# A change to a kernel

A Trainium2 kernel in raw Bass. Each change is traced through the code before it is run; then its result is given, and at the end why.

## The inputs

From the reference program:

~~~python
D_MODEL = 1024
BATCH = 1
SEQ = 512
DEPTH = 2
DEC_BATCH = 8
DEC_SEQ = 1
PAST_LEN = 1024
PAGE_SIZE = 128
SB_HEADS = 8
SB_HEAD_DIM = 64
D_SB = SB_HEADS * SB_HEAD_DIM
Q_BLOCK = 128
SB_BIAS_INIT = -7.0
POOL_WINDOWS = (2, 4, 8, 16)
N_POOL_GROUPS = len(POOL_WINDOWS)
D_POOL = D_MODEL // 2
POOL_GD = D_POOL // N_POOL_GROUPS
POOL_HIST = max(POOL_WINDOWS) - 1
D_CONV = D_MODEL
CONV_WIDTH = 31
CONV_HIST = CONV_WIDTH - 1
N_EXPERT_GROUPS = 4
EXPERTS_PER_GROUP = 4
N_EXPERTS = N_EXPERT_GROUPS * EXPERTS_PER_GROUP
TOP_K_IN_GROUP = 2
D_EXPERT = D_MODEL // 2
D_PLE = 256
N_AB_LAYERS = (DEPTH + 1) // 2
N_C_LAYERS = DEPTH // 2
EPS = 1e-6
kernel_name = 'stickbreak_pool_conformer_hmoe_decoder_step'
~~~

The reference program's inputs, by name, type and shape:

~~~text
x_prompt: float32 [1, 512, 1024]
x_sample: float32 [8, 1, 1024]
p_prompt: float32 [2, 1, 512, 256]
p_sample: float32 [2, 8, 1, 256]
cache_k: float32 [1, 80, 128, 8, 64]
cache_v: float32 [1, 80, 128, 8, 64]
state_pool: float32 [1, 8, 15, 512]
state_conv: float32 [1, 8, 30, 1024]
page_table: int32 [8, 8]
norm_mix: float32 [2, 1024]
norm_ffn: float32 [2, 1024]
norm_final: float32 [1024]
w_in_ab: float32 [1, 1024, 2048]
sb_bias: float32 [1, 8]
w_pool: float32 [1, 4, 128, 128]
pool_scale: float32 [1, 512]
w_out_ab: float32 [1, 1024, 1024]
w_in_c: float32 [1, 1024, 2048]
w_dw: float32 [1, 31, 1024]
b_dw: float32 [1, 1024]
ln_g_c: float32 [1, 1024]
ln_b_c: float32 [1, 1024]
w_out_c: float32 [1, 1024, 1024]
w_rg: float32 [2, 1024, 4]
b_rg: float32 [2, 4]
w_re: float32 [2, 1024, 16]
b_re: float32 [2, 16]
w_gate_e: float32 [2, 16, 1024, 512]
w_up_e: float32 [2, 16, 1024, 512]
w_down_e: float32 [2, 16, 512, 1024]
w_ple: float32 [2, 256, 1024]
w_ple_gate: float32 [2, 1024, 1024]
b_ple_gate: float32 [2, 1024]
g_ple_gate: float32 [2, 1024]
~~~

## The kernel

This version passes the check below. Parts that the changes do not touch are left out, as marked.

~~~python
from contextlib import ExitStack
import concourse.bass as bass
from concourse import mybir
ALU = mybir.AluOpType
ACT = mybir.ActivationFunctionType
F32 = mybir.dt.float32
R32 = mybir.dt.float32r
I32 = mybir.dt.int32
AX = mybir.AxisListType.X
P = 128
D = 1024
KT = D // P
TP, TS = 512, 8
T = TP + TS
# ... lines 15 to 17 left out
PAGES, PAGE = 8, 128
KEYS = 8
PIECES = 4
SUB = PAGE // KEYS
N_PHYS = 80
DPOOL, PW = 512, (2, 4, 8, 16)
HIST = 15
CW, CHIST = 31, 30
NG, NPG = 4, 4
NE = NG * NPG
F = 512
FT = F // P
DPLE = 256
EPS = 1e-6
CAP = 128
BLK = 5
EXTRA = (2 * T - 1) // CAP
UNUSED = float(1 << 20)
RING = 6
HU = 2048
# ... lines 38 to 44 stand in the diff
LOGIT_BUF = (0, 1, 2, 0, 1, 3, 2, 0)
LOGIT_FREE = (0, 0, 0, 2, 2, 0, 4, 4)
MULT = 1.0 / D
G_MIX, G_FFN, G_FIN, B_DW, LN_G, LN_B, B_PG, G_PG, P_SC = 0, 16, 32, 40, 48, 56, 64, 80, 96
N_PRM = 100
def unit_plan():
    units = [("w_in_ab", c) for c in (0, 1, 3, 2)]
    units += [("k", b) for b in range(TS)] + [("v", b) for b in range(TS)]
    units += [("w_out_ab", c) for c in range(2)]
    first_expert = []
    for layer in range(2):
        if layer:
            units += [("w_in_c", c) for c in (0, 2, 1, 3)] + [("w_out_c", c) for c in range(2)]
        first_expert.append(len(units))
        units += [("gate", layer, 0), ("up", layer, 0)]
        for e in range(1, NE):
            units += [("gate", layer, e), ("up", layer, e), ("down", layer, e - 1)]
        units += [("down", layer, NE - 1)]
        units += [("w_ple", layer), ("y", layer, 0), ("y", layer, 1), ("w_pg", layer, 0), ("w_pg", layer, 1)]
        units += [("gparts", layer, 0), ("glow", layer), ("gparts", layer, 1)]
# ... lines 65 to 78 left out
def dense_plan():
    order = [("x", i, "dve") for i in range(5)] + [("params", 0, "dve")]
    def norm(i):
        order.append(("norm", i, "act"))
    def moe(layer):
        order.append(("logits", layer, "act"))
        norm(1 if layer == 0 else 4)
        order.append(("turned", layer, "dve"))
        order.extend(("rows", (layer, i), "act") for i in range(NRT))
        order.append(("rank", layer, "dve"))
        order.append(("table", layer, "dve"))
        order.extend(("pT", (layer, i), "act") for i in range(2))
        for m in range(KT):
            order.append(("pvalue", (layer, m), "dve"))
            if m >= 4:
                order.append(("combine", (layer, m - 4), "dve"))
        order.append(("combine", (layer, 4), "dve"))
    def ple(layer):
        order.append(("pgate", (layer, 0), "dve"))
        norm(2 if layer == 0 else 5)
        order.extend(("pgate", (layer, m), "dve") for m in range(1, KT))
    norm(0)
    order += [("q", m, "act") for m in range(4)] + [("qrow", 0, "act")]
    order += [("k", m, "act") for m in range(4)] + [("krow", i, "act") for i in range(3)]
    order += [("u", m, "act") for m in range(4)] + [("srow", 0, "act"), ("urow", 0, "dve")]
    order += [("v", i, "act") for i in range(3)]
# ... lines 105 to 114 stand in the diff
        order += [("convp", m + 1, "act")] if m + 1 < KT else []
        order += [("conv", m, "act")]
    order += [("mean", 0, "act"), ("var", 0, "act")]
    order += [("woutc", m, "dve") for m in range(KT)]
    moe(1)
    ple(1)
    norm(6)
    order += [("y", i, "act") for i in range(5)]
    jobs, drains = {}, {"act": 0, "dve": 0}
    for n, (name, i, engine) in enumerate(order):
        drains[engine] += 1
        jobs[(name, i)] = (n, engine, drains[engine])
    return jobs
JOBS = dense_plan()
BY_NUMBER = sorted(JOBS.values())
def decoder_step(nc, a, out):
    with ExitStack() as ctx:
        def sb(name, shape, dt=F32):
            return ctx.enter_context(nc.sbuf_tensor(name, shape, dt))
        def sb_parts(name, shape):
# ... lines 135 to 148 left out
        hT = sb("hT", [P, KT, T])
        xnT, xnT_r = sb_parts("xnT", [P, KT, T])
        slots = [sb_parts(f"ring{i}", [P, 4096]) for i in range(RING)]
        sq = sb("sq", [P, 2, 528])
        rms = sb("rms", [P, T])
        rstd = sb("rstd", [P, T])
        ident = sb("ident", [P, P])
        tri = sb("tri", [P, P])
        before = sb("before", [P, P])
        ones = sb("ones", [P, P])
        prm = sb("prm", [P, N_PRM])
# ... lines 160 to 175 left out
        after = sb("after", [P, P])
        fold = sb("fold", [P, NG + NE])
        arena, arena_r = sb_parts("arena", [P, 16100])
# ... lines 179 to 208 left out
        zs3 = [zs[:, 0, :], zs[:, 1, :], xnT[:, 4:KT, :].rearrange("p k t -> p (k t)")[:, 0:1280],
               arena[:, 0:1280]]
        spare = [xnT[:].rearrange("p k t -> p (k t)")[:, 3360:4000], sq[:].rearrange("p a b -> p (a b)")[:, 0:640]]
# ... lines 212 to 282 left out
        ch_rows = shaped(arena[0:120, ar.at:ar.at + 2 * D], (2, D))
        diag = ar(PAIRS, P)
        csig = ar(2, T)
# ... lines 286 to 288 left out
        flat_x = xnT[:].rearrange("p k t -> p (k t)")
# ... lines 290 to 299 left out
        s_filled = sem("s_filled")
        s_drained = {"act": sem("s_drained_act"), "dve": sem("s_drained_dve")}
        s_dve = sem("s_dve")
# ... lines 303 to 306 left out
        s_xn = sem("s_xn")
# ... lines 308 to 347 left out
        s_cin, s_chs = sem("s_cin"), sem("s_chs")
        s_csig, s_cu = sem("s_csig"), sem("s_cu")
# ... lines 350 to 359 left out
        def fill_wait(pe, name, i):
            n = JOBS[(name, i)][0]
            if n >= 4:
                _, engine, count = BY_NUMBER[n - 4]
                pe.wait_ge(s_drained[engine], count)
            return slot(n)
        def drain_wait(eng, name, i):
            n = JOBS[(name, i)][0]
            eng.wait_ge(s_filled, n + 1)
            return slot(n)
# ... lines 370 to 379 left out
        def h_wait(eng, upd, k):
            if upd == "x":
                eng.wait_ge(s_drained["dve"], JOBS[("x", 4)][2])
            elif upd[:3] == "ple":
                eng.wait_ge(s_h, 8 * int(upd[3]) + k + 1)
            else:
                job = ("combine", (int(upd[3]), 4)) if upd[:3] == "moe" else (upd, k)
                eng.wait_ge(s_drained["dve"], JOBS[job][2])
# ... lines 388 to 393 left out
        def used_wait(eng, n):
# ... lines 395 to 404 left out
            else:
                last = {"w_in_ab": lambda c: ("qkvu"[c], 2 if c == 2 else 3), "w_out_ab": lambda c: ("wout", 4 * c + 3),
                        "w_in_c": lambda c: ("ca", 4 * (c % 2) + 3), "w_out_c": lambda c: ("woutc", 4 * c + 3),
# ... lines 408 to 528 left out
        def _(pool):
# ... lines 530 to 537 left out
            def link(ins):
                steps[0] += 1
                ins.then_inc(s_pool, 1)
                pool.wait_ge(s_pool, steps[0])
# ... lines 542 to 624 left out
            for layer in range(2):
# ... lines 626 to 708 left out
                if layer == 0:
                    pool.wait_ge(s_filled, JOBS[("combine", (layer, 4))][0] + 1)
                    hs = a["state_conv"][0].rearrange("(g b) r c -> g (b r) c", g=2)
                    for g in range(2):
                        pool.dma_start(ch_rows[:, g, :], hs[g]).then_inc(s_cin, 16)
                    h_wait(pool, "ple0", KT - 1)
# ... lines 715 to 720 left out
        def _(act):
            steps = [0]
            def link(ins):
                steps[0] += 1
                ins.then_inc(s_act, 1)
                act.wait_ge(s_act, steps[0])
            for name, row in (("norm_mix", G_MIX), ("norm_ffn", G_FFN), ("b_ple_gate", B_PG), ("g_ple_gate", G_PG)):
# ... lines 728 to 734 left out
            def copy_out(name, i, dst, src_of):
                s = drain_wait(act, name, i)
                nc.scalar.activation(dst, src_of(s), ACT.Copy).then_inc(s_drained["act"], 1)
            def halves(s):
                return s[:, :, 0:HALF]
            def square(q, k, src):
                if k >= 2:
                    act.wait_ge(s_sqadd, 8 * q + k - 1)
                nc.scalar.activation(sq[:, k % 2, 0:T], src[:, k, :], ACT.Square).then_inc(s_sq, 1)
            def norm(i, upd, squared=0):
                for k in range(squared, KT):
                    h_wait(act, upd, k)
                    square(i + (i > 3), k, hT)
                s = drain_wait(act, "norm", i)
                nc.scalar.activation(rms[:].rearrange("p (a b) -> p a b", a=2), halves(s), ACT.Sqrt,
                                     bias=eps[:], scale=MULT).then_inc(s_drained["act"], 1)
            act.wait_ge(s_const, 1)
            norm(0, "x")
            two = lambda t: t.rearrange("p (a b) -> p a b", a=2)
            for m in range(4):
                copy_out("q", m, two(qT[:, m, :]), halves)
            copy_out("qrow", 0, q_row[:, 0, :], lambda s: s[0:TS, 0, :])
            for m in range(4):
                copy_out("k", m, two(kT[:, m, :]), halves)
# ... lines 759 to 761 left out
            for m in range(4):
                copy_out("u", m, two(up[:, m, PAD:PAD + T]), halves)
# ... lines 764 to 775 left out
            for h in range(SBH):
                zb, eb = zs3[LOGIT_BUF[h]], ex[:, h % 2, :]
                act.wait_ge(s_zf, h + 1)
                if LOGIT_FREE[h]:
                    act.wait_ge(s_pv, LOGIT_FREE[h])
                nc.scalar.activation(zb, z, ACT.Identity, bias=sbb[:, h:h + 1], scale=DH ** -0.5).then_inc(s_zs, 1)
                act.wait_ge(s_ab, h + 1)
                link(nc.scalar.activation(eb, eb, ACT.Exp))
                nc.scalar.activation(eb, eb, ACT.Ln, bias=one[:], scale=1.0).then_inc(s_ln, 1)
                if h:
                    weights(h - 1)
                if h == 0:
                    act.wait_ge(s_za, 1)
                    link(nc.scalar.activation(flat(zl), flat(zl), ACT.Exp))
                    nc.scalar.activation(flat(zl), flat(zl), ACT.Ln, bias=one[:], scale=1.0).then_inc(s_zw, 1)
                if h == 1:
                    act.wait_ge(s_za, 2)
                    nc.scalar.activation(flat(zz), flat(zz), ACT.Exp).then_inc(s_zw, 1)
            weights(SBH - 1)
            act.wait_ge(s_vout, 32)
# ... lines 796 to 801 stand in the diff
                for k in range(KT):
                    h_wait(act, upd, k)
                    square(i + (i > 3), k, hT)
                    nc.scalar.activation(hg[:, k, :], hT[:, k, :], ACT.Copy,
                                         scale=prm[:, G_FFN + 8 * layer + k:G_FFN + 8 * layer + k + 1]).then_inc(s_hg, 1)
                copy_out("logits", layer, two(lparts), halves)
                s = drain_wait(act, "norm", i)
                nc.scalar.activation(rs[:, 22, 0:NRT], s[0:RT, 0, 0:NRT], ACT.Sqrt, bias=eps[0:RT, :], scale=MULT
                                     ).then_inc(s_drained["act"], 1)
                act.wait_ge(s_rtok, layer + 1)
                for i in range(NRT):
                    s = drain_wait(act, "rows", (layer, i))
                    par = i % 2
                    seen = (3 if par == 0 else 2) * layer + i // 2
                    if seen:
                        act.wait_ge(s_xr[par], 16 * seen)
                    nc.scalar.activation(xr[:, par, :].rearrange("p (a b) -> p a b", a=2), s[0:RT, :, :],
                                         ACT.Copy, scale=rs[:, 21, i:i + 1]).then_inc(s_drained["act"], 1)
                    act.wait_ge(s_drained["act"], JOBS[("rows", (layer, i))][2])
                    act.dma_start(x_rows[layer][i * RT:(i + 1) * RT, :], xr[:, par, :]).then_inc(s_xr[par], 16)
# ... lines 822 to 826 left out
                def high_part(hu0, j, free=True):
# ... lines 828 to 833 left out
                    nc.scalar.activation(high[hu0 % 4], unit(n)[:, at:at + HU], ACT.Copy).then_inc(s_hi, 1)
                def turn_tokens(e, base=NE * layer):
                    act.wait_ge(s_xtf, base + e + 1)
                    nc.scalar.activation(xgT_r, ps[:, 6:8, :].rearrange("p a (k c) -> p (a k) c", c=CAP),
                                         ACT.Copy).then_inc(s_xt, 1)
                def result(e, par, j, base=NE * layer):
# ... lines 840 to 842 left out
                    nc.scalar.activation(yo[:, par, :].rearrange("p (a b) -> p a b", a=2), ps[:, 2:4, :], ACT.Copy
                                         ).then_inc(s_y, 1)
                def expert_step(e0, j, last=False, base=NE * layer):
# ... lines 846 to 862 left out
                    nc.scalar.activation(hidT_r, ps[:, 4, :].rearrange("p (k c) -> p k c", c=CAP),
                                         ACT.Copy).then_inc(s_ht, 1)
# ... lines 865 to 884 left out
                with act.If(more > 0):
                    with act.Fori(0, EXTRA) as n:
                        column = act.value_load(extra[0:1, 0, bass.ds(n, 1)], min_val=0, max_val=NE * BLK - 1)
                        with act.If(column > 0):
                            act.wait_ge(o["xtf"], n + 1)
                            nc.scalar.activation(xgT, ps[:, 6:8, :].rearrange("p a (k c) -> p (a k) c", c=CAP),
                                                 ACT.Copy).then_inc(o["xt"], 1)
# ... lines 892 to 894 left out
                            nc.scalar.activation(hidT, ps[:, 4, :].rearrange("p (k c) -> p k c", c=CAP),
                                                 ACT.Copy).then_inc(o["ht"], 1)
                s = drain_wait(act, "pT", (layer, 0))
                nc.scalar.activation(pT[:, :, 0:TP], s, ACT.Copy).then_inc(s_drained["act"], 1)
                s = drain_wait(act, "pT", (layer, 1))
                nc.scalar.activation(pT[:, :, TP:T], s[:, 0, 0:16].rearrange("p (k c) -> p k c", k=2),
                                     ACT.Copy).then_inc(s_drained["act"], 1)
                def gate_high(q):
# ... lines 903 to 908 left out
                    nc.scalar.activation(hi, w, ACT.Copy).then_inc(s_whi, 1)
# ... lines 910 to 912 left out
                for i in range(4):
                    act.wait_ge(s_yg[i], 32 * (layer + 1))
                    nc.scalar.activation(y0[:, i * D:(i + 1) * D], y0[:, i * D:(i + 1) * D], ACT.Copy,
                                         scale=w128[:, 0, i:i + 1]).then_inc(s_ya, 1)
                act.wait_ge(s_yg[4], 16 * (layer + 1))
                nc.scalar.activation(y8[:, 0, :], y8[:, 0, :], ACT.Copy, scale=w8[:, 0:1]).then_inc(s_ya, 1)
                for k in range(KT):
                    h_wait(act, f"moe{layer}", k)
                    nc.scalar.activation(gx_hi[:, k, :], hT[:, k, 0:TP], ACT.Copy,
                                         scale=prm[:, G_PG + 8 * layer + k:G_PG + 8 * layer + k + 1]).then_inc(s_xhi, 1)
                    if k in (1, 2):
                        square(2 if layer == 0 else 6, k - 1, hT)
                for k in range(2, KT):
                    square(2 if layer == 0 else 6, k, hT)
                gate_high(1)
                act.wait_ge(s_gpf, 2 * layer + 1)
                s = slot(JOBS[("pgate", (layer, 0))][0])
                nc.scalar.activation(part, s[:, 1, :], ACT.Copy).then_inc(s_gpart, 1)
                norm(2 if layer == 0 else 5, f"moe{layer}", squared=KT)
                for m in range(KT):
                    if m == 4:
                        act.wait_ge(s_gpf, 2 * layer + 2)
                        s = slot(JOBS[("pgate", (layer, 4))][0])
                        nc.scalar.activation(part, s[:, 1, :], ACT.Copy).then_inc(s_gpart, 1)
                    act.wait_ge(s_drained["dve"], JOBS[("pgate", (layer, m))][2])
                    nc.scalar.activation(sig[:, m % 2, :], sig[:, m % 2, :], ACT.Sigmoid,
                                         bias=prm[:, B_PG + 8 * layer + m:B_PG + 8 * layer + m + 1]
                                         ).then_inc(s_gsig, 1)
                    if m in (1, 3):
                        gate_high(m // 2 + 2)
# ... lines 943 to 958 stand in the diff
                def pair_weights(m):
                    k = m - CONV_DVE
                    for r in range(PAIRS):
                        if k:
                            act.wait_ge(s_dused, PAIRS * (k - 1) + r + 1)
                        nc.scalar.activation(diag[:, r, 0:64], fold64, ACT.Copy, scale=wdw[:, m, 2 * r:2 * r + 1])
                        if r < PAIRS - 1:
                            nc.scalar.activation(diag[:, r, 64:P], fold64, ACT.Copy,
                                                 scale=wdw[:, m, 2 * r + 1:2 * r + 2]).then_inc(s_diag, 1)
                        else:
                            nc.scalar.activation(diag[:, r, 64:P], fold64, ACT.Copy, scale=0.0)
                            nc.scalar.activation(dlast[:, k, :], ident[:], ACT.Copy,
                                                 scale=wdw[:, m, CW - 1:CW]).then_inc(s_diag, 1)
                def pair_sums(m):
                    copy_out("convp", m, pairs[m % 2], lambda s: s)
                def folded(m):
                    s = drain_wait(act, "conv", m)
                    nc.scalar.activation(acc[:, m, 0:TP], s[:, 0, :], ACT.Identity,
                                         bias=prm[:, B_DW + m:B_DW + m + 1], scale=1.0).then_inc(s_drained["act"], 1)
# ... lines 978 to 985 left out
                s = drain_wait(act, "mean", 0)
                nc.scalar.activation(two(rms[:]), halves(s), ACT.Copy, scale=MULT).then_inc(s_drained["act"], 1)
                for k in range(KT):
                    act.wait_ge(s_xc, k + 1)
                    square(4, k, acc)
                s = drain_wait(act, "var", 0)
                nc.scalar.activation(two(rms[:]), halves(s), ACT.Sqrt, bias=eps[:], scale=MULT).then_inc(s_drained["act"], 1)
                for k in range(KT):
                    act.wait_ge(s_lnx, k + 1)
                    nc.scalar.activation(xnT[:, k, :], acc[:, k, :], ACT.Silu, bias=prm[:, LN_B + k:LN_B + k + 1],
                                         scale=prm[:, LN_G + k:LN_G + k + 1]).then_inc(s_silu, 1)
            for k in range(KT - 2, KT):
                h_wait(act, "ple1", k)
                square(7, k, hT)
                final_rows(k)
            s = drain_wait(act, "norm", 6)
            nc.scalar.activation(rms[:, 0:4], s[:, 0, 0:4], ACT.Sqrt, bias=eps[:], scale=MULT)
            nc.scalar.activation(rms[0:TS, 4:5], s[0:TS, 0, 4:5], ACT.Sqrt, bias=eps[0:TS, :], scale=MULT
                                 ).then_inc(s_drained["act"], 1)
            act.wait_ge(s_ytok, 1)
            for i in range(5):
                n = P if i < 4 else TS
                s = drain_wait(act, "y", i)
                nc.scalar.activation(y_tok[0:n, i, :].rearrange("p (a b) -> p a b", a=2), s[0:n, :, :], ACT.Copy,
                                     scale=rstd[0:n, i:i + 1]).then_inc(s_drained["act"], 1)
        @block.vector
        def _(dve):
            steps = [0]
            v = nc.vector
            def link(ins):
                steps[0] += 1
                ins.then_inc(s_dve, 1)
                dve.wait_ge(s_dve, steps[0])
            def halves(s):
                return s[:, :, 0:HALF]
            def two(t):
                return t.rearrange("p (a b) -> p a b", a=2)
            def add_square(q, k):
                if k:
                    dve.wait_ge(s_sq, 8 * q + k + 1)
                    if k >= 2:
                        dve.wait_ge(s_sqadd, 8 * q + k)
                    v.tensor_tensor(rstd[:], sq[:, 0, 0:T] if k == 1 else rstd[:], sq[:, k % 2, 0:T], ALU.add
                                    ).then_inc(s_sqadd, 2 if k == 1 else 1)
            def norm(i, upd, gain, added=0):
                for k in range(added, KT):
                    add_square(i + (i > 3), k)
                dve.wait_ge(s_drained["act"], JOBS[("norm", i)][2])
                link(v.reciprocal(rstd[:], rms[:]))
                for k in range(KT):
                    h_wait(dve, upd, k)
                    v.scalar_tensor_tensor(xnT[:, k, :], hT[:, k, :], prm[:, gain + k:gain + k + 1], rstd[:],
                                           ALU.mult, ALU.mult).then_inc(s_xn, 1)
# ... lines 1039 to 1043 left out
            for i in range(4):
                s = drain_wait(dve, "x", i)
                v.tensor_copy(hT[:, 2 * i:2 * i + 2, 0:TP], s).then_inc(s_drained["dve"], 1)
            s = drain_wait(dve, "x", 4)
            v.tensor_copy(hT[:, :, TP:T], s[:, 0, 0:KT * TS].rearrange("p (k c) -> p k c", k=KT)
                          ).then_inc(s_drained["dve"], 1)
            s = drain_wait(dve, "params", 0)
            v.tensor_copy(prm[:], s[:, 1, 0:N_PRM])
# ... lines 1052 to 1056 left out
            link(v.reciprocal(cfix[:], cfix[:]))
# ... lines 1058 to 1060 left out
            norm(0, "x", G_MIX)
# ... lines 1062 to 1071 left out
            def pool_group(g, w):
# ... lines 1073 to 1082 left out
                link(v.tensor_reduce(rstd[:, 8 * g:8 * g + 8], hist[:, g, :, HIST + 1 - w:], AX, ALU.add))
                link(v.scalar_tensor_tensor(up[:, g, PAD + TP:PAD + T], rstd[:, 8 * g:8 * g + 8], 1.0 / w,
# ... lines 1085 to 1087 left out
            s = drain_wait(dve, "urow", 0)
# ... lines 1089 to 1141 left out
            def attend_out(p):
                dve.wait_ge(s_pv, 2 * p + 2)
                v.tensor_copy(xnT[:, p, 0:TP], ps[:, 6, :]).then_inc(s_ot, 1)
# ... lines 1145 to 1163 left out
            for j in range(4):
                v.tensor_copy(xnT[0:64, j, TP:T], own[0:64, j, :, 2 * j])
                ins = v.tensor_copy(xnT[64:P, j, TP:T], own[64:P, j, :, 2 * j + 1])
            ins.then_inc(s_own, 1)
            for m in range(4):
                s = drain_wait(dve, "poolproj", m)
                v.tensor_scalar(two(xnT[:, 4 + m, :]), halves(s), prm[:, P_SC + m:P_SC + m + 1], None, ALU.mult
                                ).then_inc(s_drained["dve"], 1)
            def add_to_h(name, i, m):
                s = drain_wait(dve, name, i)
                v.tensor_tensor(two(hT[:, m, :]), two(hT[:, m, :]), halves(s), ALU.add).then_inc(s_drained["dve"], 1)
            def router_weights(layer):
                dve.wait_ge(s_rin, 64 * (layer + 1))
                link(v.memset(wrg, 0.0))
                gains = prm[:, G_FFN + 8 * layer:G_FFN + 8 * layer + KT]
                v.tensor_tensor(wrg[:, :, 0:20], wr, gains.unsqueeze(2).broadcast_to([P, KT, 20]), ALU.mult
                                ).then_inc(s_wrg, 1)
            for m in range(KT):
                add_to_h("wout", m, m)
                if m:
                    add_square(1, m - 1)
                if m == 4:
                    router_weights(0)
            add_square(1, KT - 1)
            for layer in range(2):
                dve.wait_ge(s_rc, layer + 1)
                b4 = lambda t: t.unsqueeze(2).broadcast_to([RT, NRT, 4])
                dve.wait_ge(s_drained["act"], JOBS[("norm", 1 if layer == 0 else 4)][2])
                link(v.reciprocal(rs[:, 21, 0:NRT], rs[:, 22, 0:NRT]))
                dve.sem_inc(s_rtok, 1)
                s = drain_wait(dve, "turned", layer)
# ... lines 1195 to 1226 left out
                s = drain_wait(dve, "rank", layer)
# ... lines 1228 to 1250 left out
                link(v.reciprocal(r5(18), r5(18)))
                link(v.tensor_scalar(r5(19), rs[:, 1, 0:NRT], 1.0, None, ALU.add))
                link(v.reciprocal(r5(19), r5(19)))
                link(v.tensor_tensor(wts[:, 0, :], r5(18), r5(19), ALU.mult))
                link(v.tensor_tensor(wts[:, 1, :], wts[:, 0, :], rs[:, 1, 0:NRT], ALU.mult))
                s = drain_wait(dve, "table", layer)
# ... lines 1257 to 1350 left out
                def gate_low_tokens(k):
                    dve.wait_ge(s_xhi, KT * layer + k + 1)
                    v.scalar_tensor_tensor(gate_low(layer)[:, k, :], hT[:, k, 0:TP],
                                           prm[:, G_PG + 8 * layer + k:G_PG + 8 * layer + k + 1],
                                           gx_hi[:, k, :].bitcast(F32), ALU.mult, ALU.subtract).then_inc(s_xn, 1)
                def gated(m):
# ... lines 1357 to 1359 left out
                    v.tensor_tensor(hT[:, m, :], hT[:, m, :], gv[:, m % 2, :], ALU.add).then_inc(s_h, 1)
                def add_block(i):
                    s = drain_wait(dve, "combine", (layer, i))
                    n = P if i < 4 else TS
                    h = hT[:, :, i * P:i * P + n]
# ... lines 1365 to 1367 left out
                for m in range(KT):
                    s = drain_wait(dve, "pvalue", (layer, m))
                    v.tensor_copy(two(gvp[:, m, :]), halves(s)).then_inc(s_drained["dve"], 1)
# ... lines 1371 to 1378 left out
                    gate_low_tokens(k)
                v.tensor_tensor(xs[:, :, 0:TS], hT[:, :, TP:T], prm[:, G_PG + 8 * layer:G_PG + 8 * layer + KT].unsqueeze(2)
                                .broadcast_to([P, KT, TS]), ALU.mult).then_inc(s_xs, 1)
                for k in range(1, KT):
                    add_square(2 if layer == 0 else 6, k)
                gate_low_half(1)
                dve.wait_ge(s_drained["act"], JOBS[("norm", 2 if layer == 0 else 5)][2])
                link(v.reciprocal(rgate, rms[:]))
                for m in range(KT):
                    s = drain_wait(dve, "pgate", (layer, m))
                    v.tensor_tensor(sig[:, m % 2, :], s.rearrange("p a b -> p (a b)")[:, 0:T], rgate, ALU.mult
                                    ).then_inc(s_drained["dve"], 1)
                    if m:
                        gated(m - 1)
                    if m in (2, 3):
                        gate_low_half(m)
                    if m >= 4:
                        add_square(3 if layer == 0 else 7, m - 4)
                gated(KT - 1)
# ... lines 1398 to 1405 stand in the diff
                        ins = v.tensor_copy(c3[:, :, 0:CHIST],
                                            s[:, k // 2, 240 * (k % 2):240 * (k % 2) + 240].rearrange(
                                                "p (b r) -> p b r", b=TS))
                    ins.then_inc(s_drained["dve"], 1)
                dve.wait_ge(s_cuz, 1)
                def taps(first, last):
                    for n in range(first, last):
                        m, c = n // CW, n % CW
                        x, tap, y = cu[:, m, c:c + TP], wdw[:, m, c:c + 1], acc[:, m, 0:TP]
                        if c == 0:
                            link(v.tensor_scalar(y, x, tap, prm[:, B_DW + m:B_DW + m + 1], ALU.mult, ALU.add))
                        else:
                            link(v.scalar_tensor_tensor(y, x, tap, y, ALU.mult, ALU.add))
                        if c == CW - 1:
                            dve.sem_inc(s_acc, 1)
                def sample_sums(m):
                    link(v.tensor_tensor(cprod.rearrange("p (b r) -> p b r", b=TS),
                                         chs[:, m, :].rearrange("p (b r) -> p b r", b=TS),
                                         wdw[:, m, :].unsqueeze(1).broadcast_to([P, TS, CW]), ALU.mult))
# ... lines 1425 to 1432 stand in the diff
                    c3 = chs[:, m, :].rearrange("p (b r) -> p b r", b=TS)
                    v.tensor_tensor(c3[:, :, CHIST], csig[:, m % 2, TP:T], s[:, 1, TP - HALF:HALF], ALU.mult
# ... lines 1435 to 1443 stand in the diff
                    v.tensor_tensor(acc[:, k, :], acc[:, k, :], rms[:], ALU.subtract).then_inc(s_xc, 1)
                dve.wait_ge(s_drained["act"], JOBS[("var", 0)][2])
                link(v.reciprocal(rstd[:], rms[:]))
                for k in range(KT):
                    v.tensor_tensor(acc[:, k, :], acc[:, k, :], rstd[:], ALU.mult).then_inc(s_lnx, 1)
                for m in range(KT):
                    add_to_h("woutc", m, m)
                    if m:
                        add_square(5, m - 1)
                    if m == 4:
                        router_weights(1)
                add_square(5, KT - 1)
            for k in range(KT - 3, KT):
                add_square(7, k)
            dve.wait_ge(s_drained["act"], JOBS[("norm", 6)][2])
            v.reciprocal(rstd[:, 0:4], rms[:, 0:4])
            v.reciprocal(rstd[0:TS, 4:5], rms[0:TS, 4:5]).then_inc(s_ytok, 1)
        @block.tensor
        def _(pe):
            mm = nc.tensor.matmul
            def tr(dst, src, n):
                return nc.tensor.transpose(dst, src, ident[0:n, 0:n])
            def filled(ins):
                ins.then_inc(s_filled, 1)
            xn_seen = [0]
            def xn_wait(k):
                pe.wait_ge(s_xn, 8 * xn_seen[0] + k + 1)
            sq_seen = [0]
            def square_sums(name, i):
                s = fill_wait(pe, name, i)
                pe.wait_ge(s_sqadd, 8 * (sq_seen[0] + 1))
                for half in range(2):
                    ins = mm(s[:, half, 0:HALF], ones[:], rstd[:, half * HALF:(half + 1) * HALF], start=True, stop=True)
                filled(ins)
                sq_seen[0] += 1
            def token_sums(i, rows, count):
                s = fill_wait(pe, "norm", i)
                pe.wait_ge(s_sqadd, 8 * (sq_seen[0] + 1))
                for n in range(count):
                    last = min(T, (n + 1) * rows)
                    ins = mm(s[0:last - n * rows, 0, n:n + 1], rstd[:, n * rows:last], ones[:, 0:1], start=True, stop=True)
                filled(ins)
                sq_seen[0] += 1
            def channels(name, i, w, n, src=xnT, wait=None):
                s = fill_wait(pe, name, i)
# ... lines 1489 to 1494 left out
                filled(ins)
            pe.wait_ge(s_const, 1)
            for i in range(4):
                pe.wait_ge(*((s_in, 16) if i < 2 else (s_rest, 32)))
                s = fill_wait(pe, "x", i)
                for k in range(2):
                    for t in range(4):
                        ins = tr(s[:, k, t * P:(t + 1) * P], x_tok[:, t, (2 * i + k) * P:(2 * i + k + 1) * P], P)
                filled(ins)
            s = fill_wait(pe, "x", 4)
            for k in range(KT):
                ins = tr(s[:, 0, k * TS:(k + 1) * TS], x_smp[:, k * P:(k + 1) * P], TS)
            filled(ins)
            s = fill_wait(pe, "params", 0)
            pe.wait_ge(s_in2, 16 * 12)
            tr(s[:, 1, 0:N_PRM], prm_rows, N_PRM)
            for k in range(KT):
                ins = tr(s[:, 1, 128 + k * CW:128 + (k + 1) * CW], dw_rows[:, k * P:(k + 1) * P], CW)
            filled(ins)
            square_sums("norm", 0)
# ... lines 1515 to 1520 left out
            s = fill_wait(pe, "qrow", 0)
            pe.wait_ge(s_drained["act"], JOBS[("q", 3)][2])
            for m in range(4):
                ins = tr(s[0:TS, 0, m * P:(m + 1) * P], qT[:, m, TP:T], P)
            filled(ins)
            project("k", 1)
            for i in range(3):
                s = fill_wait(pe, "krow", i)
                if not i:
                    pe.wait_ge(s_drained["act"], JOBS[("k", 3)][2])
                for b in range(2 if i < 2 else 1):
                    t = 2 * i + b
                    rows = P if t < 4 else TS
                    for m in range(4):
                        ins = tr(s[0:rows, b, m * P:(m + 1) * P], kT[:, m, t * P:t * P + rows], P)
                filled(ins)
            project("u", 3)
            s = fill_wait(pe, "srow", 0)
            pe.wait_ge(s_drained["act"], JOBS[("u", 3)][2])
            for m in range(4):
                ins = tr(s[0:TS, 0, m * P:(m + 1) * P], up[:, m, PAD + TP:PAD + T], P)
            filled(ins)
            s = fill_wait(pe, "urow", 0)
            pe.wait_ge(s_hist, 16)
            for m in range(4):
                tr(s[0:HIST, 0, m * P:(m + 1) * P], up[:, m, PAD + TP - HIST:PAD + TP], P)
                ins = tr(s[:, 1, m * 120:(m + 1) * 120], hist_rows[:, m * P:(m + 1) * P], 120)
            filled(ins)
            n = UNIT[("w_in_ab", 2)]
            unit_wait(pe, n)
            for i in range(3):
                s = fill_wait(pe, "v", i)
                for b in range(2 if i < 2 else 1):
                    t = 2 * i + b
                    rows = P if t < 4 else TS
                    for k in range(KT):
                        ins = mm(s[0:rows, b, :], xnT[:, k, t * P:t * P + rows], w_view(n)[:, k, :],
                                 start=(k == 0), stop=(k == KT - 1))
                filled(ins)
# ... lines 1560 to 1650 left out
            for layer in range(2):
                s = fill_wait(pe, "logits", layer)
                pe.wait_ge(s_wrg, layer + 1)
                for first in (0, 4):
                    h_wait(pe, "wout" if layer == 0 else "woutc", first + 3)
                    for half in range(2):
                        for k in range(first, first + 4):
                            g = 32 * (k % 4)
                            ins = mm(s[g:g + 32, half, 0:HALF], wrg[:, k, :], hT[:, k, half * HALF:(half + 1) * HALF],
                                     start=(first == 0), stop=(first == 4))
                filled(ins)
                token_sums(1 if layer == 0 else 4, RT, NRT)
                s = fill_wait(pe, "turned", layer)
# ... lines 1664 to 1666 left out
                filled(ins)
                for i in range(NRT):
                    s = fill_wait(pe, "rows", (layer, i))
                    pe.wait_ge(s_hg, KT * (layer + 1))
                    for k in range(KT):
                        ins = tr(s[0:RT, k // 4, (k % 4) * P:(k % 4 + 1) * P], hg[:, k, i * RT:(i + 1) * RT], P)
                    filled(ins)
                s = fill_wait(pe, "rank", layer)
# ... lines 1675 to 1680 left out
                filled(ins)
                s = fill_wait(pe, "table", layer)
# ... lines 1683 to 1685 left out
                filled(mm(s[0:1, 1, 0:1], ones[0:RT, 0:1], rs[:, 17, 0:1], start=True, stop=True))
                all_drained(pe, "table", layer)
                u0 = FIRST_EXPERT[layer]
                def turn_tokens(e, par, j, base=NE * layer):
# ... lines 1690 to 1692 left out
                    for k in range(KT):
                        ins = tr(ps[:, 6 + k // 4, (k % 4) * P:(k % 4 + 1) * P], xg[:, par, k * P:(k + 1) * P], P)
# ... lines 1695 to 1712 left out
                def turn_hidden(e, base=NE * layer):
# ... lines 1714 to 1716 left out
                    for k in range(FT):
                        ins = tr(ps[:, 4, k * P:(k + 1) * P], hid[:, k * P:(k + 1) * P], P)
# ... lines 1719 to 1755 left out
                with pe.If(more > 0):
# ... lines 1757 to 1759 left out
                    with pe.Fori(0, EXTRA) as n:
                        column = pe.value_load(extra[0:1, 0, bass.ds(n, 1)], min_val=0, max_val=NE * BLK - 1)
                        with pe.If(column > 0):
                            pe.wait_ge(o["xg"], 16 * n + 16)
                            for k in range(KT):
                                ins = tr(ps[:, 6 + k // 4, (k % 4) * P:(k % 4 + 1) * P], xg[:, 0, k * P:(k + 1) * P], P)
# ... lines 1766 to 1774 left out
                            for k in range(FT):
                                ins = tr(ps[:, 4, k * P:(k + 1) * P], hid[:, k * P:(k + 1) * P], P)
# ... lines 1777 to 1787 left out
                s = fill_wait(pe, "pT", (layer, 0))
                pe.wait_ge(s_pin[0], 16 * (layer + 1))
                for k in range(2):
                    for t in range(4):
                        ins = tr(s[:, k, t * P:(t + 1) * P], p_tok[:, t, k * P:(k + 1) * P], P)
                filled(ins)
                s = fill_wait(pe, "pT", (layer, 1))
                pe.wait_ge(s_pin[1], 16 * (layer + 1))
                for k in range(2):
                    ins = tr(s[:, 0, k * TS:(k + 1) * TS], p_smp[:, k * P:(k + 1) * P], TS)
                filled(ins)
# ... lines 1799 to 1802 left out
                def turn_rows(i):
                    s = fill_wait(pe, "combine", (layer, i))
                    pe.wait_ge(s_yc, NRT * layer + i + 1)
                    for d in range(KT):
                        if i < 4:
                            ins = tr(s[:, d // 4, (d % 4) * P:(d % 4 + 1) * P], y0[:, i * D + d * P:i * D + (d + 1) * P], P)
                        else:
                            ins = tr(s[:, 0, d * TS:(d + 1) * TS], y8[:, 0, d * P:(d + 1) * P], TS)
                    filled(ins)
# ... lines 1812 to 1816 left out
                def gate_products(m):
                    s = fill_wait(pe, "pgate", (layer, m))
# ... lines 1819 to 1829 left out
                    n = UNIT[("w_pg", layer, c)]
                    unit_wait(pe, n)
                    pe.wait_ge(s_xs, layer + 1)
                    for k in range(KT):
                        g = 32 * (k % 4)
                        ins = mm(s[g:g + 32, 1, :], xs[:, k, :], w_view(n)[:, k, :], start=(k < 4), stop=(k >= 4))
                    ins.then_inc(s_gpf, 1)
                def fold_samples(s, m):
                    pe.wait_ge(s_gpart, 2 * layer + m // 4 + 1)
                    filled(mm(s[:, 1, 0:TS], part[:, (m % 4) * P:(m % 4 + 1) * P], fold[:, 0:TS], start=True, stop=True))
                for c in range(2):
                    first = gate_products(4 * c)
                    gate_samples(first, c)
                    second = gate_products(4 * c + 1)
                    fold_samples(first, 4 * c)
                    if not c:
                        square_sums("norm", 2 if layer == 0 else 5)
                    fold_samples(second, 4 * c + 1)
                    for m in (4 * c + 2, 4 * c + 3):
                        fold_samples(gate_products(m), m)
# ... lines 1850 to 1871 stand in the diff
                for k in range(KT):
                    ins = tr(s[0:CHIST, k // 4, (k % 4) * P:(k % 4 + 1) * P], cu[:, k, TP:TP + CPAD], P)
                filled(ins)
                s = fill_wait(pe, "csrow", 0)
                for k in range(KT):
                    c3 = chs[:, k, :].rearrange("p (b r) -> p b r", b=TS)
                    ins = tr(s[0:TS, k // 4, (k % 4) * P:(k % 4 + 1) * P], c3[:, :, CHIST], P)
                filled(ins)
                def pair_products(m):
                    k = m - CONV_DVE
                    s = fill_wait(pe, "convp", m)
                    for r in range(PAIRS):
                        pe.wait_ge(s_diag, PAIRS * k + r + 1)
                        width = TP if r < PAIRS - 1 else TP - 1
                        for i in range(2):
                            rows = slice(64 * i, 64 * i + 64)
                            ins = mm(s[:, i, 0:width], diag[rows, r, :], cu[rows, m, 2 * r + 1:2 * r + 1 + width],
                                     start=(r == 0), stop=(r == PAIRS - 1))
                        ins.then_inc(s_dused, 1)
                    pe.wait_ge(s_dused, PAIRS * (k + 1))
                    pe.sem_inc(s_filled, 1)
                def fold_pairs(m):
                    s = fill_wait(pe, "conv", m)
# ... lines 1895 to 1900 left out
                    filled(mm(s[:, 0, 0:1], dlast[:, m - CONV_DVE, :], cu[:, m, CPAD:CPAD + 1], start=False, stop=True,
# ... lines 1902 to 1907 left out
                s = fill_wait(pe, "mean", 0)
# ... lines 1909 to 1917 left out
                filled(ins)
                s = fill_wait(pe, "var", 0)
# ... lines 1920 to 1934 left out
            for i in range(5):
                s = fill_wait(pe, "y", i)
                rows = P if i < 4 else TS
                for k in range(KT):
# ... lines 1939 to 1942 left out
                    ins = tr(s[0:rows, k // 4, (k % 4) * P:(k % 4 + 1) * P], xnT[:, k, i * P:i * P + rows], P)
                filled(ins)
# ... lines 1945 to 1968 left out
~~~

## The check

Each version is built for the chip and then run in the instruction-level simulator with its race detector on. The run must end, and the outputs must be finite and agree with the reference within bounds. A version can fail by a data race, a semaphore race, a deadlock, NaN or inf, wrong values, a read of memory that it has not written, or a refusal by the build. The simulator fills memory that was never written with NaN and refuses most reads of bytes that still belong to an earlier tile. The race detector takes semaphore waits and drains, with what follows from them, as order. Queue order serves between TensorE's matmuls and transposes, except in the row-tile case below; on another engine it does not order a compute instruction's write after an earlier compute instruction's read, whatever the distance. It also counts as data races, when nothing orders them, two engines on one PSUM bank and 32-partition quadrant, reads included; two matmuls from different row tiles of one tiling mode into one bank and quadrant; and two Pool instructions in which different Q7 cores both read or both write the same 16 partitions, the cores being counted from each operand's start partition. A wait on an engine's compute instruction covers its earlier compute instructions. Most reads of SBUF or PSUM bytes last written under another tensor's name are refused, padding included.

## Change 1, to the kernel above

~~~diff
--- before.py
+++ after.py
@@ -38,7 +38,7 @@
 NHU = 6 * NE
 PAD = 16
 CPAD = 30
-EARLY = 15
+EARLY = 13
 PAIRS = 16
 CONV_DVE = 5
 GATHERS = 3
@@ -105,10 +105,13 @@
     order += [("poolproj", m, "dve") for m in range(4)] + [("wout", m, "dve") for m in range(KT)]
     moe(0)
     ple(0)
-    norm(3)
-    order += [("chist", i, "dve") for i in range(2)]
     for m in range(KT):
-        order += [("cg", m, "act"), ("ca", m, "dve")]
+        order.append(("cg", m, "dve"))
+        if not m:
+            norm(3)
+        order.append(("ca", m, "dve"))
+        if not m:
+            order += [("chist", i, "dve") for i in range(2)]
     order += [("crow", 0, "act"), ("csrow", 0, "act")]
     order += [("convp", CONV_DVE, "act")]
     for m in range(CONV_DVE, KT):
@@ -796,6 +799,9 @@
             def final_rows(k):
                 nc.scalar.activation(xnT[:, k, :], hT[:, k, :], ACT.Copy, scale=prm[:, G_FIN + k:G_FIN + k + 1]
                                      ).then_inc(s_hg, 1)
+            def mixed(k):
+                nc.scalar.activation(xnT[:, k, :], hT[:, k, :], ACT.Copy,
+                                     scale=prm[:, G_MIX + 8 + k:G_MIX + 9 + k]).then_inc(s_xn, 1)
             for layer in range(2):
                 upd, i = ("wout", 1) if layer == 0 else ("woutc", 4)
                 act.wait_ge(s_rc, layer + 1)
@@ -943,16 +949,20 @@
                     if m >= 2:
                         h_wait(act, f"ple{layer}", m - 2)
                         square(3 if layer == 0 else 7, m - 2, hT)
+                        if not layer:
+                            mixed(m - 2)
                         if layer:
                             final_rows(m - 2)
                 if layer:
                     break
-                norm(3, "ple0", squared=KT - 2)
+                for k in range(KT - 2, KT):
+                    h_wait(act, "ple0", k)
+                    square(3, k, hT)
+                    mixed(k)
+                norm(3, "ple0", squared=KT)
                 for m in range(KT):
-                    s = drain_wait(act, "cg", m)
-                    if m >= 2:
-                        act.wait_ge(s_cu, m - 1)
-                    nc.scalar.activation(two(csig[:, m % 2, :]), halves(s), ACT.Sigmoid).then_inc(s_drained["act"], 1)
+                    act.wait_ge(s_drained["dve"], JOBS[("cg", m)][2])
+                    nc.scalar.activation(csig[:, m % 2, :], csig[:, m % 2, :], ACT.Sigmoid).then_inc(s_csig, 1)
                 copy_out("crow", 0, two(c_row), lambda s: s[0:CHIST, :, :])
                 copy_out("csrow", 0, two(cs_row), lambda s: s[0:TS, :, :])
                 act.wait_ge(s_fold, 1)
@@ -1398,8 +1408,11 @@
                 add_square(3 if layer == 0 else 7, KT - 4)
                 if layer:
                     break
-                norm(3, "ple0", G_MIX + 8, added=KT - 3)
-                for i in range(2):
+                for k in range(KT - 3, KT):
+                    add_square(3, k)
+                dve.wait_ge(s_drained["act"], JOBS[("norm", 3)][2])
+                link(v.reciprocal(rstd[:], rms[:]))
+                def history(i):
                     s = drain_wait(dve, "chist", i)
                     for k in range(4):
                         c3 = chs[:, 4 * i + k, :].rearrange("p (b r) -> p b r", b=TS)
@@ -1425,8 +1438,14 @@
                     link(v.tensor_reduce(acc[:, m, TP:T], cprod.rearrange("p (b r) -> p b r", b=TS), AX, ALU.add))
                     link(v.tensor_scalar(acc[:, m, TP:T], acc[:, m, TP:T], prm[:, B_DW + m:B_DW + m + 1], None, ALU.add))
                 for m in range(KT):
+                    s = drain_wait(dve, "cg", m)
+                    v.tensor_tensor(two(csig[:, m % 2, :]), halves(s), two(rstd[:]), ALU.mult
+                                    ).then_inc(s_drained["dve"], 1)
+                    if m:
+                        sample_sums(m - 1)
+                    dve.wait_ge(s_csig, m + 1)
+                    link(v.tensor_tensor(csig[:, m % 2, :], csig[:, m % 2, :], rstd[:], ALU.mult))
                     s = drain_wait(dve, "ca", m)
-                    dve.wait_ge(s_drained["act"], JOBS[("cg", m)][2])
                     link(v.tensor_tensor(cu[:, m, CPAD:CPAD + HALF], csig[:, m % 2, 0:HALF], s[:, 0, 0:HALF], ALU.mult))
                     link(v.tensor_tensor(cu[:, m, CPAD + HALF:CPAD + TP], csig[:, m % 2, HALF:TP],
                                          s[:, 1, 0:TP - HALF], ALU.mult))
@@ -1435,9 +1454,12 @@
                                     ).then_inc(s_drained["dve"], 1)
                     dve.wait_ge(s_drained["dve"], JOBS[("ca", m)][2])
                     dve.sem_inc(s_cu, 1)
-                    if m:
+                    if not m:
+                        for i in range(2):
+                            history(i)
+                    else:
                         taps(EARLY * (m - 1), EARLY * m)
-                    sample_sums(m)
+                sample_sums(KT - 1)
                 taps(EARLY * (KT - 1), CONV_DVE * CW)
                 dve.wait_ge(s_drained["act"], JOBS[("mean", 0)][2])
                 for k in range(KT):
@@ -1850,22 +1872,26 @@
                 xn_seen[0] += 1
                 if layer:
                     break
-                square_sums("norm", 3)
-                pe.wait_ge(s_cin, 32)
-                for i in range(2):
-                    s = fill_wait(pe, "chist", i)
-                    for k in range(4):
-                        for g in range(2):
-                            off = 240 * (k % 2) + 120 * g
-                            ins = tr(s[:, k // 2, off:off + 120], ch_rows[:, g, (4 * i + k) * P:(4 * i + k + 1) * P], 120)
-                    filled(ins)
                 for m in range(KT):
                     na, ng = UNIT[("w_in_c", m // 4)], UNIT[("w_in_c", 2 + m // 4)]
                     unit_wait(pe, ng)
                     cols = slice((m % 4) * P, (m % 4 + 1) * P)
                     channels("cg", m, w_view(ng)[:, :, cols], KT, wait=xn_wait)
+                    if not m:
+                        square_sums("norm", 3)
                     unit_wait(pe, na)
                     channels("ca", m, w_view(na)[:, :, cols], KT)
+                    if m:
+                        continue
+                    pe.wait_ge(s_cin, 32)
+                    for i in range(2):
+                        s = fill_wait(pe, "chist", i)
+                        for k in range(4):
+                            for g in range(2):
+                                off = 240 * (k % 2) + 120 * g
+                                ins = tr(s[:, k // 2, off:off + 120],
+                                         ch_rows[:, g, (4 * i + k) * P:(4 * i + k + 1) * P], 120)
+                        filled(ins)
                 xn_seen[0] += 1
                 pe.wait_ge(s_cu, KT)
                 s = fill_wait(pe, "crow", 0)
~~~

### Trace

1. The diff, in order.
 - EARLY goes 15 to 13: taps per trip over `cu`, `acc`.
 - `dense_plan`: tail becomes cg0, norm3, ca0, chist0, chist1, cg1, ca1, ...; cg moves from act to dve.
 - act: `mixed(k)` writes `xnT[:, k, :]` from `hT` and increments `s_xn`; it is called in the layer-0 pgate loop and after it.
 - act: sigmoid runs in place on `csig[:, m%2, :]`, waiting on dve's cg drain and incrementing `s_csig`.
 - dve: norm 3 keeps only the reciprocal into `rstd`; the chist copies become `history(i)`.
 - dve loop: cg scaled by `rstd` into `csig`, `sample_sums(m-1)`, wait on `s_csig`, second scale by `rstd`, then ca; `history` runs at the end of trip 0, and `sample_sums(KT-1)` after the loop.
 - pe: cg0, `square_sums("norm", 3)`, ca0, chist, then cg1 and onward.

2. Taps. At m=1, n runs over 0..12, channel 0; at m=7, 78..90, channel 2, whose `cu` was made at trip 2. The tail is `taps(91, 155)`, channels 2 to 4, with all `cu` made. Each of `CONV_DVE * CW` = 155 taps runs once. `sample_sums` writes only `acc[:, m, TP:T]` and taps only `0:TP`. Closed.

3. Algebra. With x = hT·gain, cg is the raw gate and ca the raw value. `csig` = sigmoid(cg·rstd)·rstd, then times ca gives a·rstd·sigmoid(g·rstd), the old result. T = 520 gives halves of 260, so `two(rstd[:])` fits `halves(s)`. The sample column `csig[:, m % 2, TP:T]` is also scaled by `rstd`. VectorE has one PSUM input here. Closed.

4. PSUM slots and a cycle. Numbering cg0 as n: norm3 n+1, ca0 n+2, chist0 n+3, chist1 n+4, cg1 n+5. Fill of cg0 waits for pgate4's drain, norm3 pgate5, ca0 pgate6, chist0 pgate7, chist1 cg0, cg1 norm3 (act), ca1 ca0, cg2 chist0. DVE drains cg0, ca0, chist0, chist1 in that order, matching the counts. cg0 needs `mixed(7)`, which act issues before its norm 3 drain; norm3 needs `s_sqadd`, which does not need cg0. At the last trip, cg7 waits for cg5's drain and ca7 for ca5's. No cycle is found.

5. `s_xn`. Could act's new increments meet a wait meant for `gate_low_tokens`? `mixed(0)` comes at act's m=2 after `h_wait(act, "ple0", 0)`, hence after dve's `gated(0)`, which follows all eight `gate_low_tokens` of layer 0. The counts then rise 8·seen+1..8 from act alone, and pe's `xn_wait(k)` asks for 8·seen+k+1. The total per layer is unchanged. Closed.

6. `csig` and `rstd` reuse. At m=2 dve overwrites `csig[:, 0, :]`; its last reader is the trip-0 `CHIST` product, whose completion is covered by `dve.wait_ge(s_drained["dve"], JOBS[("ca", m)][2])`. Sigmoid waits for the cg drain and dve waits `s_csig >= m+1`. `rstd` is read by pe before norm3 is filled, and dve waits for act's norm 3 drain before the linked reciprocal. Closed.

7. `xnT` written early. Are all readers of the old `xnT` finished when `mixed(m-2)` runs? It waits on pgate m drained and ple m-2, while pe may be computing pgate m+1, reading `gate_low(layer)`. In layer 1 the existing `final_rows(m - 2)` writes `xnT` at the same place, so the layer-independent gate buffers cannot be there. `gate_low(layer)` depends on the layer and its definition is left out. If the layer-0 version were in `xnT`, `mixed(0)` at m=2 would overwrite values that pgate3 to pgate7 still read. The old norm 3 wrote `xnT` only after all pgates. The printed lines neither close this nor prove it.

8. The moved history. The removed lines had the `chist` copies first, then `dve.wait_ge(s_cuz, 1)`, then trip 0, whose `link(...)` calls waited on later DVE instructions and so covered the copies before `sample_sums(0)`. What covers them now? At the end of trip 0, `history(0)` issues four copies into `c3[:, :, 0:CHIST]` for channels 0..3, the last with `.then_inc(s_drained["dve"], 1)`; `history(1)` does the same for 4..7. No wait on `s_drained["dve"]` or `s_dve` follows them. Trip m=1 then executes `drain_wait(dve, "cg", 1)`, the `csig` product with only an increment, and `sample_sums(0)`, whose first instruction reads `chs[:, m, :]` with m=0, including the 30 history columns.

9. Can another wait carry the order? `drain_wait` for cg1 waits on `s_filled`. PE's fill of cg1 waits on number n+1, norm3 on act, which completed before history. The chist1 fill waits on cg0's drain. `xn_wait` depends on act's `mixed`. `wait_ge(s_cin, 32)` is the DMA of `ch_rows`. `unit_wait` for the w_in_c weights has no printed dependence on a chist drain. The preceding `wait_ge(s_drained["dve"], JOBS[("ca", 0)][2])` covers only ca0. The first wait reaching chist0 is the link inside `sample_sums(0)`, placed after its own reading instruction. The copy into `chs[:, 0]` is thus followed by a read with no semaphore between.

10. Does VectorE queue order serve? The Trainium skill's VectorE page says the DRAIN does not make a same-engine read-after-write safe, and that a semaphore or one intervening DVE op removed the stale read it measured. Seven more copies and the `csig` product stand between, so stale data on silicon is unlikely. The check, however, takes semaphore waits and drains as order, and none lies here. Its wording on distance names a write after a read, so acceptance of this distant read is possible. For channels 1 to 7, the links of `sample_sums(0)` and later cover the copies.

11. Weighing. Values, slots and semaphore counts hold. The earliest suspicious place is `mixed` over `xnT` during the layer-0 gates, undecided by the printed lines. The firmest is `sample_sums(0)` reading `chs[:, 0, :]` after `history(0)` without a wait, present on every schedule. Both would appear as a data race. The forecast is a data race, with doubt on whether distance on the DVE queue is accepted.

Verdict before the run: it fails with a data race (chance of passing: 36 in 100).

### Result

The version failed with a data race.

~~~text
RaceCondition: Single-core race (core 0)
READ(arena) without proper synchronization with prior op WRITE(arena) which is DVE instruction #475, but this READ is only synchronized with DVE instructions through #474.
Prior Instruction I-3251 : DVE TensorCopy wait:S[s_filled]>=78 out=[dt.float32@arena_set+4336:[[16100, 128], [31, 8], [1, 30]]] in=[dt.float32@ps_set+1024:[[4096, 128], [1, 240]]] 
Current Instruction I-3262 : DVE TensorTensor out=[dt.float32@arena_set+15616:[[16100, 128], [1, 248]]] in=[dt.float32@arena_set+4336:[[16100, 128], [1, 248]], dt.float32@wdw_set:[[248, 128], [0, 8], [1, 31]]] op=AluOpType.mult  update:S[s_dve]++1
~~~

## Trying a fix

Step 8 found this. I-3251, DVE #475, is `history(0)`'s first copy, writing `chs[:, 0, :]` at arena+4336; I-3262 is the product in `sample_sums(0)`. Order reaches only #474. DVE must wait for the `chist` drains; after the loop, one wait covers all eight copies.

~~~diff
--- before.py
+++ after.py
@@ -1458,4 +1458,5 @@
                         for i in range(2):
                             history(i)
+                        dve.wait_ge(s_drained["dve"], JOBS[("chist", 1)][2])
                     else:
                         taps(EARLY * (m - 1), EARLY * m)
~~~

The `chist` 1 count is reached by the last copy, and a wait on it covers the seven before it, so `sample_sums(0)` and all later channels read finished history. DVE has already issued every counted increment, so no cycle arises. The earlier reads of `xnT` in step 7 ran without a report, which speaks against a race there. What remains is a later fault in trips 1 to 7, in left-out waits, or in values. Chance of passing: 80 in 100.

The patched version passed the check.

The run confirms the forecast and the cause; on a chip the patched version was not run. The patch cures the fault for the check and keeps the whole change. "DVE must wait for the `chist` drains" is too strong: for `sample_sums(0)` the `chist` 0 drain is enough, since later links cover channels 4 to 7. What it gives up is starting trip 1's `csig` product before `history(1)` has completed.

## Why change 1 failed

The deciding rule, that DVE queue order is no order here for a read after a write, comes from the check and the message. In the earlier kernel the copies came before trip 0, whose `link(...)` waits covered them before `sample_sums(0)`. The Trainium skill's VectorE page measured that one intervening DVE op removed the stale read. Eight stand between here, so a chip is likely unharmed (not run).

On a chip. Only the checker objects to this; by the code and the pages no harm to the result on a chip follows (not run).

The trace in hindsight. The trace's forecast was right, by the real cause: steps 8 and 9 decided it, and the message settles step 10's doubt about a distant read. Step 1 is false in "norm 3 keeps only the reciprocal": `add_square(3, k)` for k = 5, 6, 7 and the wait also stay. Step 2 is false in "`sample_sums` writes only `acc[:, m, TP:T]`": it also writes `cprod`. Step 8 is loose in "The removed lines had": the copies and `dve.wait_ge(s_cuz, 1)` are kept lines, and only the copies' place changes. None of these bears on the fault. Step 7 rested on the left-out `gate_low` definition; the patched version still has `mixed` at that place and passed, so the simulator found no race there. Steps 5 and 9 leaned in part on left-out lines (the `gate_low_tokens` loop, `unit_wait`).

To carry over. When a block of VectorE copies moves to a later place, find the first VectorE read of each copied buffer and check that a semaphore wait or a drain covering the copies stands before it; the waits that covered them at the old place do not move along.
